# A change to a kernel

A Trainium2 kernel in raw Bass. Each change is traced through the code before it is run; then its result is given, and at the end why.

## The inputs

From the reference program:

~~~python
D_MODEL = 1024
BATCH = 1
SEQ = 1024
DEPTH = 2
N_A = DEPTH // 2
N_B = DEPTH - N_A
RET_HEADS = 4
RET_QK_DIM = D_MODEL // RET_HEADS
RET_V_DIM = 2 * D_MODEL // RET_HEADS
RET_CHUNK = 128
ROPE_BASE = 10000.0
RET_IN_WIDTH = 2 * RET_HEADS * RET_QK_DIM + 2 * RET_HEADS * RET_V_DIM
FOX_HEADS = 16
FOX_HEAD_DIM = D_MODEL // FOX_HEADS
Q_BLOCK = 128
FORGET_BIAS_CENTER = 2.0
D_FF = 4 * D_MODEL
EPS = 1e-6
MAX_POS_OFFSET = 4096
kernel_name = "yoco_retention_forgetting_attention_adaln"
_drawn_inputs = setup_inputs
def setup_inputs(seed: int = 0) -> dict:
    key = jax.random.key(seed)
    ks = jax.random.split(key, 24)
    f32 = jnp.float32
    D = D_MODEL
    def w(k, shape, fan_in, s=1.0):
        return jax.random.normal(k, shape, f32) * (s * fan_in ** -0.5)
    def gain(k, shape):
        return 1.0 + 0.02 * jax.random.normal(k, shape, f32)
    x = jax.random.normal(ks[0], (BATCH, SEQ, D), f32)
    c = jax.random.normal(ks[1], (BATCH, D), f32)
    offset = jax.random.randint(ks[2], (BATCH, 1), 0, MAX_POS_OFFSET, dtype=jnp.int32)
    positions = offset + jnp.arange(SEQ, dtype=jnp.int32)[None, :]
    return {
        "x": x,
        "c": c,
        "positions": positions,
        "norm_mix_gain": gain(ks[3], (DEPTH, D)),
        "norm_mlp_gain": gain(ks[4], (DEPTH, D)),
        "w_ada": w(ks[5], (DEPTH, D, 6 * D), D, 0.5),
        "b_ada": 0.02 * jax.random.normal(ks[6], (DEPTH, 6 * D), f32),
        "w_mlp_in": w(ks[7], (DEPTH, D, D_FF), D),
        "w_mlp_out": w(ks[8], (DEPTH, D_FF, D), D_FF),
        "ret_w_in": w(ks[9], (N_A, D, RET_IN_WIDTH), D),
        "ret_norm_gain": gain(ks[10], (N_A, RET_HEADS, RET_V_DIM)),
        "ret_w_out": w(ks[11], (N_A, RET_HEADS * RET_V_DIM, D), RET_HEADS * RET_V_DIM),
        "kv_norm_gain": gain(ks[12], (D,)),
        "kv_w_ada": w(ks[13], (D, 2 * D), D, 0.5),
        "kv_b_ada": 0.02 * jax.random.normal(ks[14], (2 * D,), f32),
        "kv_w": w(ks[15], (D, 2 * D + FOX_HEADS), D),
        "forget_bias": FORGET_BIAS_CENTER + 0.1 * jax.random.normal(ks[16], (FOX_HEADS,), f32),
        "k_norm_gain": gain(ks[17], (FOX_HEAD_DIM,)),
        "fox_w_in": w(ks[18], (N_B, D, 2 * D), D),
        "q_norm_gain": gain(ks[19], (N_B, FOX_HEAD_DIM)),
        "fox_w_out": w(ks[20], (N_B, D, D), D),
    }
def setup_inputs(seed=0):
    import zlib
    import numpy as np
    out = dict(_drawn_inputs(seed))
    spreads = {}
    factors = {'norm_mix_gain': 7.494,
     'norm_mlp_gain': 4.746,
     'ret_norm_gain': 8.0,
     'kv_norm_gain': 31.413,
     'kv_b_ada': 8.0,
     'forget_bias': 8.0,
     'k_norm_gain': 32.922,
     'q_norm_gain': 32.906}
    for name, (base, spread) in spreads.items():
        noise = np.random.default_rng([zlib.crc32(name.encode()), seed]).standard_normal(out[name].shape)
        drawn = base * np.exp(spread * noise) if base else spread * noise
        out[name] = __import__('jax').numpy.asarray(drawn.astype(out[name].dtype))
    for name, factor in factors.items():
        out[name] = (out[name] * factor).astype(out[name].dtype)
    return out
~~~

## The kernel

This version passes the check below. Parts that the changes do not touch are left out, as marked.

~~~python
from contextlib import ExitStack
import numpy as np
import concourse.bass as bass
from concourse import mybir
ALU = mybir.AluOpType
ACT = mybir.ActivationFunctionType
AX = mybir.AxisListType
F32 = mybir.dt.float32
F32R = mybir.dt.float32r
BF16 = mybir.dt.bfloat16
I32 = mybir.dt.int32
P = 128
D = 1024
S = 1024
KT = D // P
HALF = 512
# ... lines 17 to 21 left out
FOX_HEADS = 16
# ... lines 23 to 27 left out
W_MLP0 = 32
W_FK, W_FV = 64, 68
W_FQ, W_OG = 72, 76
W_FOX = 80
W_MLP1 = 84
# ... lines 33 to 39 stand in the diff
class Tally:
    def __init__(self, sem):
        self.sem, self.n, self.run = sem, 0, 0
    def add(self, ins):
        ins.then_inc(self.sem, 1)
# ... lines 45 to 55 left out
def build(nc, x, vec_a, vec_b, forget_bias, positions, w_ada, kv_w_ada, w_mlp_in, w_mlp_out, ret_w_in,
          ret_w_out, kv_w, fox_w_in, fox_w_out, ret_decay, out):
    with ExitStack() as ctx:
        def sem(name):
            return ctx.enter_context(nc.semaphore(name))
        def sb(name, shape, dt=F32):
            return ctx.enter_context(nc.sbuf_tensor(name, shape, dt))
        def region(nbytes, *layouts):
            base, sets = nc.sbuf_base, []
            for layout in layouts:
                with ExitStack() as scope:
                    sets.append([scope.enter_context(nc.sbuf_tensor(n, s, d)) for n, s, d in layout])
                    assert nc.sbuf_base - base <= nbytes + 64, (layout[0][0], nc.sbuf_base - base)
# ... lines 69 to 81 stand in the diff
            [("z_hi", [P, 4, S], F32R), ("z_lo", [P, 4, S], F32R)],
            [("stage", [P, 6, S], F32), ("cosT", [P, S], F32), ("sinT", [P, S], F32)],
            [("under_stage", [P, 6, S], F32), ("wf_hi", [P, KT, P], F32R), ("wf_lo", [P, KT, P], F32R)])
        w_raw = sb("w_raw", [P, 2, 2048])
        w_hi = sb("w_hi", [P, 2, 2048], F32R)
        w_lo = sb("w_lo", [P, 2, 2048], F32R)
        misc = sb("misc", [P, 5, S])
        rstd = sb("rstd", [P, S])
# ... lines 90 to 96 stand in the diff
        rows_b = sb("rows_b", [67, P])
        ada = sb("ada", [P, 112])
        bias_a = sb("bias_a", [P, 112])
        vec = sb("vec", [P, 67])
        c_act = sb("c_act", [P, KT])
# ... lines 102 to 107 stand in the diff
        sq_out = misc[:, 0:2, :]
        ada_raw = misc[:, 0:2, :]
        ada_acc = misc[:, 2, :]
        y_ret = misc[:, 0:2, :].rearrange("p a (b n) -> p (a b) n", n=HALF)
# ... lines 112 to 121 stand in the diff
        bank = [ps[:, b // 2, b % 2, :] for b in range(8)]
        ada_ps = bank[6]
        stat_ps = pair[0]
        def scratch(name, shape):
            return nc.dram_tensor(name, shape, F32, kind="Internal").ap()
        qk_s = scratch("qk_s", (16, P, S))
        g_s = scratch("g_s", (16, P, S))
        v_s = scratch("v_s", (S, 2 * D))
        fk_s = scratch("fk_s", (8, P, S))
# ... lines 131 to 137 stand in the diff
        w_loaded = [sem(f"w_loaded{i}") for i in range(2)]
        ada_loaded = [sem(f"ada_loaded{i}") for i in range(2)]
        hi_done, lo_done = sem("hi_done"), sem("lo_done")
        w_begun = sem("w_begun")
        a_full, a_free = sem("a_full"), sem("a_free")
        d_full, d_free = sem("d_full"), sem("d_free")
        sq_ready, sq_used, stat_full = sem("sq_ready"), sem("sq_used"), sem("stat_full")
        var_ready, rstd_done = sem("var_ready"), sem("rstd_done")
        xn_ready, h_done, h_hi_done, h_lo_done = (
            sem("xn_ready"), sem("h_done"), sem("h_hi_done"), sem("h_lo_done"))
        dve_step, act_step = sem("dve_step"), sem("act_step")
        vec_ps, vec_sb, c_done, mod_done = sem("vec_ps"), sem("vec_sb"), sem("c_done"), sem("mod_done")
        ada_acc_done, ada_ps_done, ada_read = sem("ada_acc_done"), sem("ada_ps_done"), sem("ada_read")
        angle_ready, trig_done = sem("angle_ready"), sem("trig_done")
        rot_done = sem("rot_done")
        t_full, t_copied = sem("t_full"), sem("t_copied")
        hsq_ready, hsum_full = sem("hsq_ready"), sem("hsum_full")
        hvar_ready, hrstd_done = sem("hvar_ready"), sem("hrstd_done")
        hn_done = sem("hn_done")
        z_ready, z_hi_done, z_lo_done = sem("z_ready"), sem("z_hi_done"), sem("z_lo_done")
        ret_loaded, ret_g_loaded, att_done = sem("ret_loaded"), sem("ret_g_loaded"), sem("att_done")
        score_full, score_done = sem("score_full"), sem("score_done")
        y_full, y_copied, y_squared, y_used = sem("y_full"), sem("y_copied"), sem("y_squared"), sem("y_used")
        ysq_used, yvar_full, yvar_ready, yrstd_done = (
# ... lines 162 to 178 stand in the diff
            return t[:, slot, k * 256 + u * P:k * 256 + (u + 1) * P]
        def out_part(t, slot, m, k):
            return t[:, slot, k * 512 + m * P:k * 512 + (m + 1) * P]
        xin = [stage[:, t, :] for t in range(6)] + [cosT[:], sinT[:]]
        def squared(a):
            return misc[:, 0:2, :] if a else stage[:, 4:6, :]
# ... lines 185 to 187 left out
        def _(sp):
# ... lines 189 to 191 left out
            def load_pair(p, slot, src, first=False):
                if not first:
                    sp.wait_ge(lo_done, p - 1)
                dst = w_raw[:, slot, :].rearrange("p (k m) -> p k m", k=src.shape[1])
                sp.dma_start(dst, src).then_inc(w_loaded[slot], 16)
            def in_pair(w, col):
                return in_w(w)[:, :, bass.ds(col, 256)]
            def out_pair(w, row, j):
                rows = w[bass.ds(row, 512), :].rearrange("(k p) n -> p k n", p=P)
# ... lines 201 to 250 left out
        def _(pool):
# ... lines 252 to 264 left out
            def wait_run(waited, value):
                pool.wait_ge(const_ready, 3)
                pool.wait_ge(waited, value)
# ... lines 268 to 270 left out
            def v_tiles(dst, unit):
                return dst.rearrange("(b p) n -> p b n", p=P)[:, :, bass.ds(unit * P, P)]
# ... lines 273 to 299 left out
            def load_head(h):
                def tiles(src, first, n):
                    return src[bass.ds(first, n)].rearrange("a p n -> p a n")
                pool.dma_start(rq[:], tiles(qk_s, h * 2, 2)).then_inc(ret_loaded, 16)
                pool.dma_start(rk[:], tiles(qk_s, h * 2 + 8, 2)).then_inc(ret_loaded, 16)
# ... lines 305 to 320 left out
            with pool.Fori(0, 2) as i:
                for j in range(4):
                    spill(j, fk_s[bass.ds(i * 4 + j, 1)].rearrange("a p n -> p (a n)"),
                          hn_done, i * 4 + (j + 3))
            with pool.Fori(0, 2) as i:
# ... lines 326 to 376 stand in the diff
        def _(act):
            step = Tally(act_step)
            def prep(p, slot, first=False):
                act.wait_ge(w_loaded[slot], (p // 2) * 16 + 16 if isinstance(p, int) else p * 8 + (16 - 8 * slot))
                if not first:
                    act.wait_ge(w_begun, p)
                nc.scalar.activation(w_hi[:, slot, :], w_raw[:, slot, :], ACT.Copy).then_inc(hi_done, 1)
# ... lines 384 to 390 left out
            def root(a):
                act.wait_ge(stat_full, a + 1)
                nc.scalar.activation(rstd[:], stat_ps, ACT.Ln, bias=EPS).then_inc(var_ready, 1)
                act.wait_ge(var_ready, a + 1)
                nc.scalar.activation(rstd[:], rstd[:], ACT.Exp, scale=-0.5).then_inc(rstd_done, 1)
# ... lines 396 to 438 left out
            with act.Fori(0, RET_HEADS) as h:
                def y_out(hf):
# ... lines 441 to 443 left out
                    for v in range(VT):
                        nc.scalar.activation(y_ret[:, v, :], bank[v], ACT.Copy).then_inc(y_copied, 1)
# ... lines 446 to 454 left out
                    nc.scalar.activation(rstd_ret, rstd_ret, ACT.Exp, scale=-0.5).then_inc(yrstd_done, 1)
                    for v in range(VT):
                        act.wait_ge(z_ready, h * 8 + (4 * hf + v + 1))
                        nc.scalar.activation(z_hi[:, v, hf * HALF:(hf + 1) * HALF], z_ret[:, v % 2, :], ACT.Copy)\
                          .then_inc(z_hi_done, 1)
                y_out(0)
# ... lines 461 to 473 stand in the diff
                        nc.scalar.activation(z_hi[:, j, :], relu_out[:, j % 2, :], ACT.Square)\
                          .then_inc(z_hi_done, 1)
                    prep(s * 4 + (w_base + 3), 1)
                    if not fin:
                        prep(s * 4 + (w_base + 4), 0)
                with act.Fori(0, trips) as s:
                    slice_(s)
                if last:
                    slice_(trips, fin=True)
# ... lines 483 to 489 stand in the diff
                    act.wait_ge(stage_dma[j], i * 16 + slot_base)
                    nc.scalar.activation(stage[:, j, :], pair[(a_base + j) % 2], ACT.Copy).then_inc(a_free, 1)
                def head_squares(i, j):
                    act.wait_ge(a_free, i * 4 + (a_base + j + 1))
                    act.wait_ge(hn_done, i * 4 + (u_base + j + 1))
                    nc.scalar.activation(stage[:, T_SLOT + j % 2, :], stage[:, j, :], ACT.Square)\
                      .then_inc(hsq_ready, 1)
                def head_root(i, j):
                    t = stage[:, T_SLOT + j % 2, :]
                    act.wait_ge(hsum_full, i * 4 + (u_base + j + 1))
                    nc.scalar.activation(t, pair[2 + j % 2], ACT.Ln, bias=EPS).then_inc(hvar_ready, 1)
                    act.wait_ge(hvar_ready, i * 4 + (u_base + j + 1))
                    nc.scalar.activation(t, t, ACT.Exp, scale=-0.5).then_inc(hrstd_done, 1)
# ... lines 503 to 523 left out
            nc.scalar.activation(wf_hi[:, :, 0:FOX_HEADS], wf_raw[:], ACT.Copy).then_inc(wf_hi_done, 1)
            act.wait_ge(a_full, A_FF + 1)
            nc.scalar.activation(misc[0:FOX_HEADS, 0, :], pair[A_FF % 2][0:FOX_HEADS, :], ACT.Identity,
                                 bias=f_bias[:, 0:1]).then_inc(a_free, 1)
# ... lines 528 to 531 left out
            nc.scalar.activation(misc[0:FOX_HEADS, 1, :], misc[0:FOX_HEADS, 1, :], ACT.Ln, bias=1.0)\
              .then_inc(f_ln, 1)
            act.wait_ge(a_full, A_FQ)
            h_high(3, ADA1)
            for j in range(2):
# ... lines 537 to 569 stand in the diff
        @block.vector
        def _(dve):
            step = Tally(dve_step)
            TT, TS, STT = nc.vector.tensor_tensor, nc.vector.tensor_scalar, nc.vector.scalar_tensor_tensor
            def chain(ins):
# ... lines 575 to 580 left out
            def ada_tile(chunk, k):
                dve.wait_ge(ada_loaded[k % 2], chunk * 64 + (16 * (k // 2) + 16))
                if k == 0:
                    ins = TS(ada_acc, ada_raw[:, 0, :], c_act[:, 0:1], None, ALU.mult)
                else:
                    dve.wait_ge(ada_acc_done, chunk * 8 + k)
                    ins = STT(out=ada_acc, in0=ada_raw[:, k % 2, :], scalar=c_act[:, k:k + 1], in1=ada_acc,
                              op0=ALU.mult, op1=ALU.add)
                ins.then_inc(ada_acc_done, 1)
            def ada_columns(chunk):
                dve.wait_ge(ada_ps_done, chunk + 1)
                cols = bass.ds(chunk * 8, 8)
                TT(ada[:, cols], ada_ps[:, 0:8], bias_a[:, cols], ALU.add).then_inc(ada_read, 1)
# ... lines 594 to 698 left out
            with dve.Fori(0, RET_HEADS) as h:
# ... lines 700 to 706 left out
                def z(hf, v):
                    cols = slice(hf * HALF, (hf + 1) * HALF)
# ... lines 709 to 718 left out
                def z_low(hf, v):
                    cols = slice(hf * HALF, (hf + 1) * HALF)
                    n = h * 8 + (4 * hf + v + 1)
                    dve.wait_ge(z_hi_done, n)
                    TT(z_lo[:, v, cols], z_ret[:, v % 2, :], z_hi[:, v, cols].bitcast(F32), ALU.subtract)\
                        .then_inc(z_lo_done, 1)
# ... lines 725 to 736 left out
                z_low(1, 3)
                for m in range(8):
                    if m == 0:
                        prep(h * 2 + (W_RET + 1), 1)
                    if m == 4:
# ... lines 742 to 752 stand in the diff
                        if j % 2 == 0:
                            prep(s * 4 + (w_base + j // 2 + 1), (j // 2 + 1) % 2)
                        dve.wait_ge(a_free, s * 4 + (a_base + j + 1))
                        dve.wait_ge(z_lo_done, s * 4 + (z_base + j - 1))
                        TT(sq_out[:, j % 2, :], relu_out[:, j % 2, :], relu_out[:, j % 2, :], ALU.mult)\
                            .then_inc(z_ready, 1)
                        low(j)
                    for m in range(8):
                        if m == 0:
                            prep(s * 4 + (w_base + 3), 1)
                        if m == 4 and not fin:
                            prep(s * 4 + (w_base + 4), 0)
                        add_job(s * 8 + d_base, m, gate)
                with dve.Fori(0, trips) as s:
                    slice_(s)
                if last:
                    slice_(trips, fin=True)
            def norm(a, b, scale_at, gain_at):
                modulation(b, scale_at, gain_at)
                if a is not None:
# ... lines 773 to 779 stand in the diff
                    STT(out=stage[:, j, :], in0=stage[:, j, :], scalar=vec[:, gain_at:gain_at + 1],
                        in1=stage[:, T_SLOT + j % 2, :], op0=ALU.mult, op1=ALU.mult).then_inc(hn_done, 1)
                with dve.Fori(0, trips) as i:
                    prep(i * 2 + (w_base + 1), 1)
                    prep(i * 2 + (w_base + 2), 0)
# ... lines 785 to 801 left out
            TT(wf_lo[:, :, 0:H16], wf_raw[:], wf_hi[:, :, 0:H16].bitcast(F32), ALU.subtract).then_inc(wf_lo_done, 1)
            f_val, f_soft, f_one, f_sum = (misc[0:H16, n, :] for n in (0, 1, 2, 3))
            dve.wait_ge(a_free, A_FF + 1)
            STT(out=f_soft, in0=f_val, scalar=-1.0, in1=f_val, op0=ALU.mult, op1=ALU.max).then_inc(f_abs, 1)
# ... lines 806 to 808 left out
            nc.vector.tensor_tensor_scan(f_val, f_one, f_soft, 0.0, ALU.mult, ALU.add).then_inc(f_cum, 1)
            dve.wait_ge(f_cum, 1)
            TS(f_soft, f_val, -1.0, None, ALU.mult).then_inc(f_cum, 1)
            for j in range(4):
                dve.wait_ge(stage_dma[j], E_FV)
            norm(None, 3, ADA1 + 8, MIX0_G + 8)
            chain(TS(vec[:, QG:QG + 1], vec[:, QG:QG + 1], float(FOX_DH) ** -0.5, None, ALU.mult))
            for j in range(2):
                dve.wait_ge(stage_dma[T_SLOT + j], T_FQ)
            head_norms(2, W_FQ, A_FQ, 8, QG)
            with dve.Fori(0, 2) as i:
                for j in (0, 2):
                    prep(i * 2 + (W_OG + j // 2 + 1), (j // 2 + 1) % 2)
            with dve.Fori(0, 2) as g:
                with dve.Fori(0, 2) as pp:
                    for par in range(2):
# ... lines 825 to 858 stand in the diff
                    if m == 4:
# ... lines 860 to 866 stand in the diff
            def split_product(outs, hi, lo, b_hi, b_lo, k, last_k, begin, end):
                first, last = k == 0, k == last_k
                for hf in range(2):
                    cols = slice(hf * HALF, (hf + 1) * HALF)
                    m = MM(outs[hf], hi, b_hi[:, k, cols], start=first, stop=False)
# ... lines 872 to 874 left out
                for hf in range(2):
                    cols = slice(hf * HALF, (hf + 1) * HALF)
# ... lines 877 to 879 left out
            def in_unit(p, slot, u, a_job, a_par, h_ready=None):
                if u == 0:
                    pe.wait_ge(lo_done, p + 1)
                pe.wait_ge(a_free, a_job - 1)
                outs = (bank[2 * a_par], bank[2 * a_par + 1])
                for k in range(KT):
                    if h_ready is not None:
                        pe.wait_ge(h_lo_done, h_ready + k + 1)
                    split_product(outs, in_part(w_hi, slot, u, k), in_part(w_lo, slot, u, k), h_hi, h_lo, k,
                                  KT - 1, w_begun if (u == 0 and k == 0) else None, a_full)
            def out_job(p, slot, m, d_job, z_count=None):
                if m % 4 == 0:
                    pe.wait_ge(lo_done, p + 1)
                pe.wait_ge(d_free, d_job + m)
                outs = (bank[4 + 2 * (m % 2)], bank[5 + 2 * (m % 2)])
                for k in range(4):
                    if m == 0 and z_count is not None:
                        pe.wait_ge(z_lo_done, z_count + (k + 1))
                    split_product(outs, out_part(w_hi, slot, m % 4, k), out_part(w_lo, slot, m % 4, k), z_hi, z_lo,
                                  k, 3, w_begun if (m % 4 == 0 and k == 0) else None, d_full)
            def norm_sums(a):
                for n, src in enumerate((rstd[:], squared(a)[:, 0, :], squared(a)[:, 1, :])):
                    if n == 0:
                        pe.wait_ge(sq_used, 5 * a + 5)
                    else:
                        pe.wait_ge(sq_ready, 8 * a + 6 + n)
                    for hf in range(2):
                        cols = slice(hf * HALF, (hf + 1) * HALF)
# ... lines 908 to 919 left out
            nc.tensor.transpose(bank[7][:, 0:112], rows_a[:], ident[0:112, 0:112]).then_inc(vec_ps, 1)
            nc.tensor.transpose(bank[7][:, 128:195], rows_b[:], ident[0:67, 0:67]).then_inc(vec_ps, 1)
# ... lines 922 to 939 left out
            def in_two_units(p, slot, a_job, a_par, h_ready):
                pe.wait_ge(lo_done, p + 1)
                for k in range(KT):
                    pe.wait_ge(h_lo_done, h_ready + k + 1)
                    for u in range(2):
                        par = (a_par + u) % 2
# ... lines 946 to 980 left out
            with pe.Fori(0, RET_HEADS) as h:
# ... lines 982 to 991 left out
                def value(n):
# ... lines 993 to 996 left out
                    last = n in (3, NB - 1)
# ... lines 998 to 1017 left out
                def half_job(m, hf):
                    out_bank = bank[4 + 2 * m + hf]
                    cols = slice(hf * HALF, (hf + 1) * HALF)
# ... lines 1021 to 1039 left out
            def mlp(trips, w_base, a_base, d_base, z_base, h_ready):
                with pe.Fori(0, trips) as s:
                    in_two_units(s * 4 + w_base, 0, s * 4 + a_base, a_base % 2, h_ready)
                    for j in (2, 3):
                        in_unit(s * 4 + (w_base + 1), 1, j % 2, s * 4 + (a_base + j), (a_base + j) % 2)
                    for m in range(8):
                        out_job(s * 4 + (w_base + 2 + m // 4), m // 4, m, s * 8 + d_base, s * 4 + z_base)
            norm_sums(1)
            mlp(8, W_MLP0, A_MLP0, D_MLP0, Z_MLP0, 8)
            def head_sums(u, j):
# ... lines 1050 to 1052 left out
                for hf in range(2):
                    cols = slice(hf * HALF, (hf + 1) * HALF)
# ... lines 1055 to 1069 left out
                in_body(i, W_OG, A_OG, 24)
            pe.wait_ge(a_free, A_MLP1)
            pe.wait_ge(hvar_ready, 16)
            with pe.Fori(0, 2) as g:
                with pe.Fori(0, 2) as pp:
# ... lines 1075 to 1126 stand in the diff
                pe.wait_ge(a_free, A_OUT + t - 1)
                for f in range(KT):
                    if t == 0:
                        pe.wait_ge(d_free, D_END - 8 + f + 2)
                    m = nc.tensor.transpose(pair[(A_OUT + t) % 2][:, f * P:(f + 1) * P], xT[:, f, t * P:(t + 1) * P],
                                            ident[:])
                m.then_inc(a_full, 1)
def kernel(x, c, positions, norm_mix_gain, norm_mlp_gain, w_ada, b_ada, w_mlp_in, w_mlp_out, ret_w_in,
# ... lines 1135 to 1143 left out
    def rows(a):
# ... lines 1145 to 1166 left out
~~~

## The check

Each version is built for the chip and then run in the instruction-level simulator with its race detector on. The run must end, and the outputs must be finite and agree with the reference within bounds. A version can fail by a data race, a semaphore race, a deadlock, NaN or inf, wrong values, a read of memory that it has not written, or a refusal by the build. The simulator fills memory that was never written with NaN and refuses most reads of bytes that still belong to an earlier tile.

## Change 1, to the kernel above

~~~diff
--- before.py
+++ after.py
@@ -33,7 +33,8 @@
 A_QK, A_V, A_G, A_MLP0 = 8, 24, 40, 56
 A_FK, A_FV, A_FF, A_FQ, A_OG, A_MLP1, A_OUT = 88, 96, 104, 105, 113, 121, 153
 D_RET, D_MLP0, D_FOX, D_MLP1, D_END = 0, 32, 96, 112, 176
-Z_RET, Z_MLP0, Z_FOX, Z_MLP1 = 0, 32, 64, 72
+Z_RET, Z_MLP0, Z_FOX, Z_MLP1 = 0, 32, 64, 80
+ZR_MLP1 = 64
 E_QK, E_V, E_G, E_FK, E_FV, E_FQ, E_OG = 16, 80, 80, 144, 176, 176, 208
 T_V, T_FK, T_FV, T_FQ = 16, 144, 144, 208
 ADA0, ADA1, ADAKV = 0, 48, 96
@@ -69,13 +70,13 @@
             sb(f"region_of_{layouts[0][0][0]}", [P, nbytes // 4])
             return sets
         xT = sb("xT", [P, KT, S])
-        (h_hi, h_lo), (rq, rk, rv, rg, rdec, rs), (fq, fk, fv, fog, pt1), (out_stage,) = region(
+        (h_hi, h_lo), (rq, rk, rv, rg, rdec, rs), (fq, fk, fv, fog, pt1, probs_short), (out_stage,) = region(
             64 * 1024,
             [("h_hi", [P, KT, S], F32R), ("h_lo", [P, KT, S], F32R)],
             [("rq", [P, 2, S], F32), ("rk", [P, 2, S], F32), ("rv", [P, 8, RET_DV], F32),
              ("rg", [P, VT, S], F32), ("rdec", [P, S], F32), ("rs", [P, 2, HALF], F32)],
-            [("fq", [P, 2, 2, S], F32), ("fk", [P, 2, 2, S], F32), ("fv", [P, 2, 8, 192], F32),
-             ("fog", [P, S], F32), ("pt1", [P, 8, HALF], F32)],
+            [("fq", [P, 2, 2, S], F32), ("fk", [P, 2, 2, S], F32), ("fv", [P, 2, 8, P], F32),
+             ("fog", [P, S], F32), ("pt1", [P, 8, HALF], F32), ("probs_short", [P, 2, HALF], F32)],
             [("out_stage", [P, 8, S], F32)])
         (z_hi, z_lo), (stage, cosT, sinT), (_, wf_hi, wf_lo) = region(
             32 * 1024,
@@ -90,7 +91,7 @@
         ident = sb("ident", [P, P])
         mean_all = sb("mean_all", [P, P])
         mean_head = sb("mean_head", [P, P])
-        one_col = sb("one_col", [P, 2])
+        one_col = sb("one_col", [P, 1])
         ident_b = sb("ident_b", [P, P], BF16)
         mask_b = sb("mask_b", [P, P], BF16)
         rows_a = sb("rows_a", [112, P])
@@ -102,6 +103,8 @@
         mod = sb("mod", [P, 5, KT])
         gain_now = sb("gain_now", [P, VT])
         neg_max = sb("neg_max", [P, 4])
+        row_sum = sb("row_sum", [P, 4])
+        inv_sum = sb("inv_sum", [P, 4])
         f_bias = sb("f_bias", [FOX_HEADS, 1])
         wf_raw = sb("wf_raw", [P, KT, FOX_HEADS])
         relu_out = misc[:, 2:4, :]
@@ -112,10 +115,9 @@
         y_sq = misc[:, 2, :].rearrange("p (b n) -> p b n", n=HALF)
         z_ret = misc[:, 3, :].rearrange("p (b n) -> p b n", n=HALF)
         rstd_ret = misc[:, 4, 0:HALF]
-        probs = misc[:, 0:2, :]
+        probs_long = misc[:, 0:2, :]
         pt0 = misc[:, 2:4, :].rearrange("p a (b n) -> p (a b) n", n=HALF)
         y_fox = misc[:, 4, :]
-        inv_sum = rstd[:, 0:HALF]
         MIX0_G, MLP_G, KV_G, RET_G, C_AT, KG, QG, FREQ = 0, 16, 32, 40, 56, 64, 65, 66
         ps = ctx.enter_context(nc.psum_tensor("ps", [P, 4, 2, HALF], F32))
         pair = [ps[:, b, :, :].rearrange("p a n -> p (a n)") for b in range(4)]
@@ -131,7 +133,7 @@
         fq_s = scratch("fq_s", (8, P, S))
         og_s = scratch("og_s", (8, P, S))
         fv_s = scratch("fv_s", (S, D))
-        fc_s = scratch("fc_s", (2, FOX_HEADS, S))
+        fc_s = scratch("fc_s", (2, FOX_HEADS, 2, S))
         const_step, const_ready = sem("const_step"), sem("const_ready")
         small_loaded, pos_loaded, wf_loaded = sem("small_loaded"), sem("pos_loaded"), sem("wf_loaded")
         stage_dma = [sem(f"stage_dma{i}") for i in range(8)]
@@ -162,17 +164,27 @@
             sem("ysq_used"), sem("yvar_full"), sem("yvar_ready"), sem("yrstd_done"))
         wf_hi_done, wf_lo_done, wf_zero = sem("wf_hi_done"), sem("wf_lo_done"), sem("wf_zero")
         f_z, f_abs, f_ln, f_cum, f_saved = sem("f_z"), sem("f_abs"), sem("f_ln"), sem("f_cum"), sem("f_saved")
-        aug_ones = sem("aug_ones")
-        fox_loaded = [sem(f"fox_loaded{i}") for i in range(2)]
-        og_loaded, og_used = sem("og_loaded"), sem("og_used")
-        logit_full, max_done, exp_done = sem("logit_full"), sem("max_done"), sem("exp_done")
+        fox_qk_loaded = [sem(f"fox_qk_loaded{i}") for i in range(2)]
+        fox_v_loaded = [sem(f"fox_v_loaded{i}") for i in range(2)]
+        og_loaded = sem("og_loaded")
+        logit_full = [sem("short_logit_full"), sem("long_logit_full")]
+        max_done, exp_done = sem("max_done"), sem("exp_done")
         pt_full, pt_copied = sem("pt_full"), sem("pt_copied")
         pv_full, pv_read = sem("pv_full"), sem("pv_read")
-        inv_done = sem("inv_done")
+        inv_done, norm_done = sem("inv_done"), sem("norm_done")
         out_done = sem("out_done")
         blocks = [(hf, b, max(P * b, HALF * hf), HALF * (hf + 1) - max(P * b, HALF * hf))
                   for hf in range(2) for b in range(4 * hf + 4)]
         NB = len(blocks)
+        fox_steps = [st for r in range(4) for st in ((0, r), (1, 4 + r))] + \
+                    [st for r in range(4) for st in ((1, r), (0, 4 + r))]
+        fox_values = [(0, 0, 7), (1, 1, 4), (1, 0, 7), (0, 1, 4)]
+        def logit_ps(n):
+            return bank[6] if n % 2 == 0 else pair[n // 2 % 2]
+        def pt_ps(n):
+            return bank[5] if n % 2 == 0 else pair[2]
+        def probs(n):
+            return (probs_short if n % 2 == 0 else probs_long)[:, n // 2 % 2, :]
         def in_w(w):
             return w.rearrange("(k p) n -> p k n", p=P)
         def in_part(t, slot, u, k):
@@ -326,51 +338,49 @@
                 for j in range(4):
                     spill_v(T_SLOT + j % 2, v_tiles(fv_s, i * 4 + j), i * 4 + (16 + j + 1))
             pool.wait_ge(f_cum, 2)
-            pool.dma_start(fc_s[0], misc[0:FOX_HEADS, 0, :]).then_inc(f_saved, 16)
-            pool.dma_start(fc_s[1], misc[0:FOX_HEADS, 1, :]).then_inc(f_saved, 16)
+            for side, rows in enumerate(((0, 2), (2, 1))):
+                for n, row in enumerate(rows):
+                    pool.dma_start(fc_s[side, :, n, :], misc[0:FOX_HEADS, row, :]).then_inc(f_saved, 16)
             with pool.Fori(0, 2) as i:
                 for j in range(4):
                     spill(j, fq_s[bass.ds(i * 4 + j, 1)].rearrange("a p n -> p (a n)"),
                           hn_done, i * 4 + (8 + j + 3))
+            for j in range(4):
+                pool.wait_ge(stage_dma[j], E_OG)
             with pool.Fori(0, 2) as i:
                 for j in range(4):
                     spill(j, og_s[bass.ds(i * 4 + j, 1)].rearrange("a p n -> p (a n)"),
                           a_free, i * 4 + (A_OG + j + 1))
-            for j in range(4):
-                pool.wait_ge(stage_dma[j], E_OG + 32)
             for j in range(2):
                 pool.wait_ge(stage_dma[T_SLOT + j], T_FQ)
-            pool.wait_ge(f_saved, 32)
-            nc.gpsimd.memset(fq[64:66, :, :, :], 1.0).then_inc(aug_ones, 1)
-            pool.wait_ge(aug_ones, 1)
-            nc.gpsimd.memset(fk[64:66, :, :, :], 1.0).then_inc(aug_ones, 1)
-            pool.wait_ge(aug_ones, 2)
-            nc.gpsimd.memset(fv[:, :, :, 64:128], 1.0).then_inc(aug_ones, 1)
-            pool.wait_ge(aug_ones, 3)
+            pool.wait_ge(f_saved, 64)
+            pool.wait_ge(a_full, A_MLP1)
             def load_fox(pr, par):
                 for hd in range(2):
                     def head_rows(src):
                         return src[bass.ds(pr, 1), 64 * hd:64 * hd + 64, :].rearrange("a p n -> p (a n)")
-                    done = fox_loaded[par]
+                    def gate_rows(side):
+                        return fc_s[side, bass.ds(pr * 2 + hd, 1), :, :].rearrange("a r n -> (a r) n")
+                    done = fox_qk_loaded[par]
                     pool.dma_start(fq[0:64, par, hd, :], head_rows(fq_s)).then_inc(done, 16)
                     pool.dma_start(fk[0:64, par, hd, :], head_rows(fk_s)).then_inc(done, 16)
-                    pool.dma_start(fq[64:65, par, hd, :], fc_s[0, bass.ds(pr * 2 + hd, 1), :]).then_inc(done, 16)
-                    pool.dma_start(fk[65:66, par, hd, :], fc_s[1, bass.ds(pr * 2 + hd, 1), :]).then_inc(done, 16)
-                    pool.dma_start(fv[:, par, :, 128 * hd:128 * hd + 64],
-                                   fv_s.rearrange("(b p) n -> p b n", p=P)[:, :, bass.ds(pr * P + 64 * hd, 64)])\
-                        .then_inc(done, 16)
+                    pool.dma_start(fq[64:66, par, hd, :], gate_rows(0)).then_inc(done, 16)
+                    pool.dma_start(fk[64:66, par, hd, :], gate_rows(1)).then_inc(done, 16)
+                pool.dma_start(fv[:, par, :, :], v_tiles(fv_s, pr)).then_inc(fox_v_loaded[par], 16)
             def load_og(pr):
                 pool.dma_start(fog[:], og_s[bass.ds(pr, 1)].rearrange("a p n -> p (a n)")).then_inc(og_loaded, 16)
             load_fox(0, 0)
+            load_fox(1, 1)
+            for j in range(4):
+                pool.wait_ge(stage_dma[j], E_OG + 32)
             load_og(0)
-            load_fox(1, 1)
             with pool.Fori(0, 3) as i:
                 for par in range(2):
-                    wait_run(og_used, i * 2 + (par + 1))
-                    load_og(i * 2 + (par + 1))
+                    wait_run(pv_read, i * 8 + (par * 4 + 6))
+                    load_og(i + i + (par + 1))
                     wait_run(pv_full, i * 8 + (par * 4 + 4))
                     load_fox(i * 2 + (par + 2), par)
-            pool.wait_ge(og_used, 7)
+            pool.wait_ge(pv_read, 30)
             load_og(7)
             sum_squares(3)
         @block.scalar
@@ -461,13 +471,13 @@
                 y_out(1)
                 prep(h * 2 + (W_RET + 1), 1)
                 prep(h * 2 + (W_RET + 2), 0)
-            def mlp(trips_from, trips, w_base, a_base, z_base, last=False):
+            def mlp(trips, w_base, a_base, ready_base, last=False):
                 def slice_(s, fin=False):
                     for j in range(4):
                         if j % 2 == 0:
                             prep(s * 4 + (w_base + j // 2 + 1), (j // 2 + 1) % 2)
                         act.wait_ge(a_full, s * 4 + (a_base + j + 1))
-                        act.wait_ge(z_ready, s * 4 + (z_base + j - 1))
+                        act.wait_ge(z_ready, s * 4 + (ready_base + j - 1))
                         nc.scalar.activation(relu_out[:, j % 2, :], pair[(a_base + j) % 2], ACT.Relu)\
                           .then_inc(a_free, 1)
                         act.wait_ge(a_free, s * 4 + (a_base + j + 1))
@@ -483,7 +493,7 @@
             squares(1, lambda k: (d_free, D_MLP0 - 8 + k + 2))
             root(1)
             h_high(1, ADA0 + 24)
-            mlp(0, 8, W_MLP0, A_MLP0, Z_MLP0)
+            mlp(8, W_MLP0, A_MLP0, Z_MLP0)
             def head_norm_phase(trips, w_base, a_base, slot_base, u_base):
                 def evac_head(i, j):
                     act.wait_ge(a_full, i * 4 + (a_base + j + 1))
@@ -537,33 +547,37 @@
                 act.wait_ge(stage_dma[T_SLOT + j], T_FQ)
             head_norm_phase(2, W_FQ, A_FQ, E_FQ, 8)
             in_phase(2, W_OG, A_OG, E_OG, 16, ACT.Sigmoid)
-            def pt_copy(pr16, st):
-                i = st % 8
-                dst = (pt0 if i < 4 else pt1)[:, 0:i + 1, (i % 4) * P:(i % 4 + 1) * P]
-                act.wait_ge(pt_full, pr16 + (st + 1))
-                nc.scalar.activation(dst, pair[2].rearrange("p (b n) -> p b n", n=P)[:, 0:i + 1, :], ACT.Copy)\
+            def pt_copy(pr16, n):
+                blk = fox_steps[n][1]
+                dst = (pt0, pt1)[blk // 4][:, 0:blk + 1, (blk % 4) * P:(blk % 4 + 1) * P]
+                act.wait_ge(pt_full, pr16 + (n + 1))
+                nc.scalar.activation(dst, pt_ps(n).rearrange("p (b n) -> p b n", n=P)[:, 0:blk + 1, :], ACT.Copy)\
                   .then_inc(pt_copied, 1)
             with act.Fori(0, 2) as g:
                 with act.Fori(0, 2) as pp:
                     for par in range(2):
                         pr16 = g * 64 + pp * 32 + par * 16
-                        for st in range(16):
-                            w = P * (st % 8 + 1)
-                            act.wait_ge(max_done, pr16 + (st + 1))
-                            nc.scalar.activation(probs[:, st % 2, 0:w], pair[st % 2][:, 0:w], ACT.Exp,
-                                                 bias=neg_max[:, st % 4:st % 4 + 1]).then_inc(exp_done, 1)
-                            if st:
-                                pt_copy(pr16, st - 1)
+                        for n in range(16):
+                            w = P * (fox_steps[n][1] + 1)
+                            act.wait_ge(max_done, pr16 + (n + 1))
+                            nc.scalar.activation(probs(n)[:, 0:w], logit_ps(n)[:, 0:w], ACT.Exp,
+                                                 bias=neg_max[:, n % 4:n % 4 + 1],
+                                                 accum_out=row_sum[:, n % 4:n % 4 + 1]).then_inc(exp_done, 1)
+                            if n:
+                                pt_copy(pr16, n - 1)
                         pt_copy(pr16, 15)
-                        act.wait_ge(z_ready, g * 4 + pp * 2 + (Z_FOX + par + 1))
-                        nc.scalar.activation(z_hi[:, bass.ds(pp * 2 + par, 1), :].rearrange("p a n -> p (a n)"),
-                                             y_fox, ACT.Copy).then_inc(z_hi_done, 1)
+                        for hf in range(2):
+                            act.wait_ge(pv_read, g * 16 + pp * 8 + (4 * par + hf + 5))
+                            nc.scalar.activation(
+                                z_hi[:, bass.ds(pp * 2 + par, 1), hf * HALF:(hf + 1) * HALF]
+                                .rearrange("p a n -> p (a n)"),
+                                y_fox[:, hf * HALF:(hf + 1) * HALF], ACT.Copy).then_inc(z_hi_done, 1)
                 prep(g * 2 + (W_FOX + 1), 1)
                 prep(g * 2 + (W_FOX + 2), 0)
             squares(3, lambda k: (d_free, D_MLP1 - 8 + k + 2))
             root(3)
             h_high(4, ADA1 + 24)
-            mlp(0, 7, W_MLP1, A_MLP1, Z_MLP1, last=True)
+            mlp(7, W_MLP1, A_MLP1, ZR_MLP1, last=True)
             for t in range(8):
                 act.wait_ge(a_full, A_OUT + t + 1)
                 nc.scalar.activation(out_stage[:, t, :], pair[(A_OUT + t) % 2], ACT.Copy).then_inc(a_free, 1)
@@ -742,11 +756,11 @@
                         prep(h * 2 + (W_RET + 2), 0)
                     add_job(h * 8, m, ADA0 + 16)
             step.end(RET_HEADS)
-            def mlp(trips, w_base, a_base, d_base, z_base, gate, last=False):
+            def mlp(trips, w_base, a_base, d_base, z_base, ready_base, gate, last=False):
                 def slice_(s, fin=False):
                     def low(j):
                         dve.wait_ge(z_hi_done, s * 4 + (z_base + j + 1))
-                        dve.wait_ge(z_ready, s * 4 + (z_base + j + 1))
+                        dve.wait_ge(z_ready, s * 4 + (ready_base + j + 1))
                         TT(z_lo[:, j, :], sq_out[:, j % 2, :], z_hi[:, j, :].bitcast(F32), ALU.subtract)\
                             .then_inc(z_lo_done, 1)
                     for j in range(4):
@@ -773,7 +787,7 @@
                     dve.wait_ge(rstd_done, a + 1)
                 normed(b)
             norm(1, 1, ADA0 + 32, MLP_G)
-            mlp(8, W_MLP0, A_MLP0, D_MLP0, Z_MLP0, ADA0 + 40)
+            mlp(8, W_MLP0, A_MLP0, D_MLP0, Z_MLP0, Z_MLP0, ADA0 + 40)
             def head_norms(trips, w_base, a_base, u_base, gain_at):
                 def apply(u, j):
                     dve.wait_ge(hrstd_done, u + (j + 1))
@@ -825,34 +839,47 @@
                         pr16 = g * 64 + pp * 32 + par * 16
                         pr4 = g * 16 + pp * 8 + par * 4
                         pr = g * 4 + pp * 2 + par
-                        def y_norm(n):
-                            hd, grp = n // 2, n % 2
-                            mine = slice(64 * hd, 64 * hd + 64)
-                            other = slice(64 - 64 * hd, 128 - 64 * hd)
-                            src = bank[6 + n % 2]
+                        def row_max(n):
+                            dve.wait_ge(logit_full[n % 2], pr * 8 + (n // 2 + 1))
+                            w = P * (fox_steps[n][1] + 1)
+                            nc.vector.tensor_reduce(neg_max[:, n % 4:n % 4 + 1], logit_ps(n)[:, 0:w],
+                                                    AX.X, ALU.max, negate=True).then_inc(max_done, 1)
+                        def scale_probs(n):
+                            dve.wait_ge(exp_done, pr16 + (n + 1))
+                            w = P * (fox_steps[n][1] + 1)
+                            inv = inv_sum[:, n % 4:n % 4 + 1]
+                            nc.vector.reciprocal(inv, row_sum[:, n % 4:n % 4 + 1]).then_inc(inv_done, 1)
+                            dve.wait_ge(inv_done, pr16 + (n + 1))
+                            TS(probs(n)[:, 0:w], probs(n)[:, 0:w], inv, None, ALU.mult).then_inc(norm_done, 1)
+                        def y_gate(n):
+                            hd, grp, src = fox_values[n]
+                            mine, cols = slice(64 * hd, 64 * hd + 64), slice(grp * HALF, (grp + 1) * HALF)
                             dve.wait_ge(pv_full, pr4 + (n + 1))
-                            nc.vector.reciprocal(inv_sum[mine, :], src[other, :]).then_inc(inv_done, 1)
-                            dve.wait_ge(inv_done, pr4 + (n + 1))
-                            TT(y_fox[mine, grp * HALF:(grp + 1) * HALF], src[mine, :], inv_sum[mine, :], ALU.mult)\
-                                .then_inc(pv_read, 1)
-                        for st in range(16):
-                            w = P * (st % 8 + 1)
-                            dve.wait_ge(logit_full, pr16 + (st + 1))
-                            nc.vector.tensor_reduce(neg_max[:, st % 4:st % 4 + 1], pair[st % 2][:, 0:w],
-                                                    AX.X, ALU.max, negate=True).then_inc(max_done, 1)
-                            if st in (6, 10, 14):
-                                y_norm(st // 4 - 1)
-                        y_norm(3)
-                        dve.wait_ge(pv_read, pr4 + 6)
-                        dve.wait_ge(og_loaded, pr * 16 + 16)
-                        TT(y_fox, y_fox, fog[:], ALU.mult).then_inc(z_ready, 1)
-                        dve.wait_ge(z_ready, pr + (Z_FOX + 1))
-                        nc.vector.memset(one_col[:, 1:2], 1.0).then_inc(og_used, 1)
-                        dve.wait_ge(z_hi_done, pr + (Z_FOX + 1))
-                        kt = bass.ds(pp * 2 + par, 1)
-                        TT(z_lo[:, kt, :].rearrange("p a n -> p (a n)"), y_fox,
-                           z_hi[:, kt, :].rearrange("p a n -> p (a n)").bitcast(F32), ALU.subtract)\
-                            .then_inc(z_lo_done, 1)
+                            ins = TT(y_fox[mine, cols], bank[src][mine, :], fog[mine, cols], ALU.mult)
+                            ins.then_inc(pv_read, 1)
+                        def z_half(hf):
+                            dve.wait_ge(pv_read, pr4 + (5 + hf))
+                            dve.wait_ge(z_hi_done, pr * 2 + (Z_FOX + hf + 1))
+                            kt, cols = bass.ds(pp * 2 + par, 1), slice(hf * HALF, (hf + 1) * HALF)
+                            TT(z_lo[:, kt, cols].rearrange("p a n -> p (a n)"), y_fox[:, cols],
+                               z_hi[:, kt, cols].rearrange("p a n -> p (a n)").bitcast(F32), ALU.subtract)\
+                                .then_inc(z_lo_done, 1)
+                        row_max(0)
+                        for n in range(16):
+                            if n == 9:
+                                scale_probs(n)
+                                dve.wait_ge(og_loaded, pr * 16 + 16)
+                                y_gate(0)
+                                y_gate(1)
+                                row_max(n + 1)
+                            elif n < 15:
+                                row_max(n + 1)
+                                scale_probs(n)
+                        scale_probs(15)
+                        y_gate(2)
+                        z_half(0)
+                        y_gate(3)
+                        z_half(1)
                 for m in range(8):
                     if m == 0:
                         prep(g * 2 + (W_FOX + 1), 1)
@@ -860,7 +887,7 @@
                         prep(g * 2 + (W_FOX + 2), 0)
                     add_job(g * 8 + D_FOX, m, ADA1 + 16)
             norm(3, 4, ADA1 + 32, MLP_G + 8)
-            mlp(7, W_MLP1, A_MLP1, D_MLP1, Z_MLP1, ADA1 + 40, last=True)
+            mlp(7, W_MLP1, A_MLP1, D_MLP1, Z_MLP1, ZR_MLP1, ADA1 + 40, last=True)
         @block.tensor
         def _(pe):
             MM = nc.tensor.matmul
@@ -1075,52 +1102,64 @@
                     for par in range(2):
                         pr16 = g * 64 + pp * 32 + par * 16
                         pr4 = g * 16 + pp * 8 + par * 4
-                        pe.wait_ge(aug_ones, 3)
                         pe.wait_ge(d_free, g * 8 + (D_FOX + 1))
-                        pe.wait_ge(fox_loaded[par], g * 320 + pp * 160 + 160)
-                        def logits(st):
-                            hd, i = st // 8, st % 8
+                        pe.wait_ge(fox_qk_loaded[par], g * 256 + pp * 128 + 128)
+                        def logits(n):
+                            hd, i = fox_steps[n]
                             w = P * (i + 1)
-                            if st >= 2:
-                                pe.wait_ge(exp_done, pr16 + (st - 1))
+                            last = n - 2 if n % 2 == 0 else n - 4
+                            if last >= 0:
+                                pe.wait_ge(exp_done, pr16 + (last + 1))
+                            dst = logit_ps(n)
                             q = fq[0:66, par, hd, i * P:(i + 1) * P]
                             if w > HALF:
-                                MM(bank[2 * (st % 2)], q, fk[0:66, par, hd, 0:HALF], start=True, stop=True)
+                                MM(dst[:, 0:HALF], q, fk[0:66, par, hd, 0:HALF], start=True, stop=True)
                             c0 = HALF * (i // 4)
-                            MM(pair[st % 2][:, c0:w], q, fk[0:66, par, hd, c0:w], start=True, stop=False)
-                            MM(pair[st % 2][:, w - P:w], ident_b[:], mask_b[:], start=False, stop=True)\
-                                .then_inc(logit_full, 1)
-                        def transposes(st):
-                            pe.wait_ge(exp_done, pr16 + (st + 1))
-                            if st >= 1:
-                                pe.wait_ge(pt_copied, pr16 + st)
-                            for b in range(st % 8 + 1):
-                                m = nc.tensor.transpose(pair[2][:, b * P:(b + 1) * P],
-                                                        probs[:, st % 2, b * P:(b + 1) * P], ident[:])
+                            MM(dst[:, c0:w], q, fk[0:66, par, hd, c0:w], start=True, stop=False)
+                            MM(dst[:, w - P:w], ident_b[:], mask_b[:], start=False, stop=True)\
+                                .then_inc(logit_full[n % 2], 1)
+                        def transposes(n):
+                            pe.wait_ge(norm_done, pr16 + (n + 1))
+                            if n:
+                                pe.wait_ge(pt_copied, pr16 + n)
+                            if n in (1, 9):
+                                pe.wait_ge(pv_read, pr4 + (2 if n == 1 else 4))
+                            for b in range(fox_steps[n][1] + 1):
+                                m = nc.tensor.transpose(pt_ps(n)[:, b * P:(b + 1) * P],
+                                                        probs(n)[:, b * P:(b + 1) * P], ident[:])
                             m.then_inc(pt_full, 1)
                         def values(n):
-                            hd, grp = n // 2, n % 2
-                            pe.wait_ge(pt_copied, pr16 + (4 * n + 4))
+                            hd, grp, dst = fox_values[n]
+                            if n % 2 == 0:
+                                pe.wait_ge(fox_v_loaded[par], g * 32 + pp * 16 + 16)
+                            pe.wait_ge(pt_copied, pr16 + (7 if n == 0 else 8 if n == 1 else 15 if n == 2 else 16))
                             pe.wait_ge(pv_read, pr4 + (n + 1))
                             pt = (pt0, pt1)[grp]
                             nb = 4 * grp + 4
                             for b in range(nb):
                                 c = max(0, P * (b - 4 * grp))
-                                m = MM(bank[6 + n % 2][:, c:HALF], fv[:, par, b, 64 * hd:64 * hd + P], pt[:, b, c:HALF],
+                                m = MM(bank[dst][:, c:HALF], fv[:, par, b, :], pt[:, b, c:HALF],
                                        start=b == 0, stop=b == nb - 1)
                             m.then_inc(pv_full, 1)
                         logits(0)
                         logits(1)
-                        for st in range(16):
-                            transposes(st)
-                            if st + 2 < 16:
-                                logits(st + 2)
-                            if st in (4, 8, 12):
-                                values(st // 4 - 1)
-                        pe.wait_ge(pt_copied, pr16 + 16)
+                        logits(3)
+                        for rnd in range(8):
+                            short, long = 2 * rnd, 2 * rnd + 1
+                            transposes(short)
+                            if rnd < 7:
+                                logits(short + 2)
+                            transposes(long)
+                            if rnd < 6:
+                                logits(long + 4)
+                            if rnd == 3:
+                                values(0)
+                                values(1)
+                        values(2)
                         values(3)
+                pe.wait_ge(pv_read, g * 16 + 18)
                 for m in range(8):
-                    out_job(g * 2 + (W_FOX + m // 4), m // 4, m, g * 8 + D_FOX, g * 4 + Z_FOX)
+                    out_job(g * 2 + (W_FOX + m // 4), m // 4, m, g * 8 + D_FOX)
             norm_sums(3)
             mlp(8, W_MLP1, A_MLP1, D_MLP1, Z_MLP1, 32)
             for t in range(8):
~~~

### Trace

1. The diff in order.
 - Constants: `Z_MLP1` 72→80, new `ZR_MLP1 = 64`.
 - Region: `fv` narrows to [P,2,8,P], and `probs_short` is added.
 - `one_col` shrinks, `row_sum`/`inv_sum` are added, `probs` becomes `probs_long`, and `fc_s` gains an axis.
 - Semaphores: separate q/k and v loads, two `logit_full`, new `norm_done`. `aug_ones` and `og_used` go.
 - Tables: `fox_steps`, `fox_values`, `logit_ps` (bank 6, pairs 0/1), `pt_ps` (bank 5, pair 2).
 - Pool: gate rows saved with ones, memsets removed, loads reordered.
 - ACT: exp with `accum_out`, `z_hi` by halves, mlp signature.
 - DVE: row maxima, probability scaling, gating, `z_lo` by halves.
 - PE: new step order, and `out_job` of the fox phase called without `z_count`.

2. Region space: fq 16384 + fk 16384 + fv 2·8·128·4 = 8192 + fog 4096 + pt1 16384 + probs_short 4096 = 65536 bytes, exactly 64 KiB. It fits.

3. Do the gate rows still give c_i − c_j? Side 0 saves rows 0 and 2 (`f_val`, `f_one`), side 1 rows 2 and 1 (`f_one`, the negated sum). The product is c·1 + 1·(−c). `f_one` is read by the scan before `f_cum` reaches 2. Four DMAs give 64, as `f_saved` is awaited. Rows 64:66 of fq and fk are therefore written without the memsets.

4. Load counts. A `load_fox` makes 8 q/k DMAs, 128 counts, and each parity loads twice per g. PE waits g·256+pp·128+128, which is 128, 256, 384, 512. V waits 16, 32, 48, 64. Reloading waits for all four `pv_full` of the pair, which follow every logit and value matmul. Overwriting h is guarded by `a_full` ≥ 121, the last OG job.

5. Logit banks. Even n uses bank 6 with w ≤ 512; odd n uses pair 0 or 1 with w 640..1024. Reuse distances are 2 and 4: `logits(2)` waits `exp_done` 1, `logits(5)` waits 2, `logits(15)` waits 12. Each is the exponent of the last user. At a new pair, `transposes(15)` has already waited `norm_done` 16. Each `logit_full` gets 8 per pair, matching `pr * 8 + (n // 2 + 1)`.

6. Could banks 4, 5 or 7 collide? `pv_read` carries an offset of 2, since the earlier code waited `pr4 + 6` for four reads.
 - `transposes(1)` writes banks 4/5 after `pv_read` ≥ pr4+2, the previous pair's four reads.
 - `values(0)` and `values(1)` wait pr4+1 and pr4+2; the latter also waits `pt_copied` 8, so ACT has left bank 4.
 - `transposes(8)` uses bank 5, while DVE reads bank 4 for `y_gate(1)`.
 - `transposes(9)` takes bank 4 only at pr4+4.
 - `values(2)` waits pr4+3 for bank 7.
 All are ordered.

7. Do DVE and PE block each other at n = 9? DVE does `scale_probs(9)`, then waits `pv_full` from `values(0)`/`values(1)`, which PE issued in round 3 needing copies 7 and 8, the V load and the previous pair's `pv_read`. PE's `transposes(9)` needs `norm_done` 10, already issued. `fog` is loaded after the earlier pair's pr4+6. No cycle.

8. Probability buffers: slot n//2%2 is reused at n+4. Before exp(n), ACT has done `pt_copy(n-2)`, so the transposes of n−4 are complete. `row_sum` slot n%4 is rewritten after `max_done` n+1, behind the reciprocal of n−4. `pt0` is rewritten at n = 8 after `pt_full`, behind `values(0)` in PE order; the Trainium skill's TensorE page states that matmuls complete in program order.

9. Counts for the z buffers. Fox now adds 2 per pair to `z_hi_done` and `z_lo_done`: 64+16 = 80 = `Z_MLP1`. It adds none to `z_ready`, which stays at 64 = `ZR_MLP1`. `z_half(0)` waits pr·2+65, `z_half(1)` pr·2+66; both agree with ACT's increments. ACT's half 0 waits pr4+5 (gates 0,1,2), half 1 waits pr4+6.

10. What orders the output projection's reads of `z_hi` and `z_lo`? In `out_job` the only such wait is `if m == 0 and z_count is not None: pe.wait_ge(z_lo_done, z_count + (k + 1))`. The fox call was `..., g * 8 + D_FOX, g * 4 + Z_FOX)` and is now `..., g * 8 + D_FOX)`, so that wait goes. In its place stands `pe.wait_ge(pv_read, g * 16 + 18)`.

11. At g = 0, the last pair has pp = 1, par = 1, pr4 = 12. `y_gate(3)` raises `pv_read` to 12+6 = 18, releasing PE. The same value 18 releases ACT: g·16+8+(4+1+5) = 18, after which ACT writes `z_hi[:, 3, 512:1024]`. DVE's `z_half(1)` then waits `z_hi_done` 72 and writes `z_lo[:, 3, 512:1024]`. Both writes come after the increment that PE waited for.

12. Does another PE wait cover them? `lo_done` ≥ 81 concerns prep 80. DVE issues it before the fox loop, as the i = 1, j = 2 trip gives `W_OG + 2 + 1 + 1` = 80. The `d_free` waits of m = 0 and 1 are 96 and 97; the fox loop entry already needed 97. So nothing there depends on the halves. `split_product` takes only `begin` and `end` semaphores; its hidden lines are not guessed at.

13. Extent of the hole. Kt 0..2 are complete: their z_half instructions precede DVE's later `y_gate(3)`, and each waited ACT's copy. Kt 3 half 0 is likewise before `y_gate(3)`. Only kt 3, half 1 is open, in both `z_hi` and `z_lo`. PE's m = 0, k = 3, hf = 1 matmuls read exactly those bytes. Earlier k matmuls take time, but time is no order. At g = 1 the same happens with 34.

14. Weighing: buffer sizes, banks, slots, counts and loads close. The unclosed access is the projection's read of the final half tile in `z_hi` and `z_lo` against ACT's and DVE's writes, on every schedule unordered. Wrong values could follow on unlucky timing, but the race detector should report the missing order first. The forecast is a data race at the first fox output projection.

Verdict before the run: it fails with a data race (chance of passing: 6 in 100).

### Result

The version failed with a data race.

~~~text
RaceCondition: Single-core race (core 0)
READ(z_hi) without proper synchronization with prior op WRITE(z_hi) which is Activation instruction #631, but this READ is only synchronized with Activation instructions through #630.
Prior Instruction I-2369 : ACT Activation out=[dt.float32r@z_hi_set:R[Activation_tmp_2367][[4096, 128], [1, 512]]] in=[dt.float32@misc_set+4608:[[5120, 128], [1, 512]], 0, 1, 0] func=ActivationFunctionType.Copy  update:S[z_hi_done]++1
Current Instruction I-7548 :  PE Matmult out=[dt.float32@ps_set+2560:[[4096, 128], [1, 512]]] in=[dt.float32r@z_hi_set+3584:[[4096, 128], [1, 512]], dt.float32r@w_hi_set+1536:[[4096, 128], [1, 128]]] start_tensor_calc=False stop_tensor_calc=False tile_size=(128, 128) tile_position=(0, 0) 
~~~

## Trying a fix

Steps 10, 11 and 13 found it: source `misc_set+4608` is `y_fox`'s second half, `z_hi_set+3584` is kt 3, half 1, and `ps_set+2560` is bank 5, m = 0. PE must wait for the group's eighth `z_lo_done`, which follows both writes, not for `pv_read`.

~~~diff
--- before.py
+++ after.py
@@ -1158,5 +1158,5 @@
                         values(2)
                         values(3)
-                pe.wait_ge(pv_read, g * 16 + 18)
+                pe.wait_ge(z_lo_done, g * 8 + (Z_FOX + 8))
                 for m in range(8):
                     out_job(g * 2 + (W_FOX + m // 4), m // 4, m, g * 8 + D_FOX)
~~~

Counts 72 and 80 are reached only after `z_half(1)` of each group's last pair. That instruction waits for ACT's `z_hi_done` and for `pv_read` at 18 or 34, so the bank reads stay ordered too. Neither ACT nor DVE needs the projection to get there, so no cycle forms, and no space changes. The remaining risk is a second fault behind the first, in the reordered loads, banks or left-out lines; the recount found none. Chance of passing: 85 in 100.

The patched version passed the check.

The run confirms that the `z_lo_done` wait closes the race and that no second fault stops the simulated run; the patched version was not run on a chip. The patch cures the fault. It gives up a possible overlap: the m = 0 matmuls on tiles 0 to 2 could start before the last half tile is finished. The wait inside `out_job`, scaled to two counts per tile for the fox call alone, would be another place to mend. The `pv_read` wait would then have to stay, since the m = 0 matmuls write bank 4, which `y_gate(3)` reads.

## Why change 1 failed

A consumer must be ordered after the last write that it reads, and a wait on a count that also releases that write does not give this order. Before the change `out_job` received `g * 4 + Z_FOX` and waited for each tile's `z_lo_done`. DVE raised that only after waiting for `z_hi_done`, so one wait ordered both buffers. The change dropped it and waits for `pv_read` instead, which `y_gate(3)` raises before the last half tile is written to either buffer. The Trainium skill's architecture page calls unsynchronised access a real hazard. Matmuls for k = 0 to 2 run first, so whether a chip reads stale data is unclear.

The trace in hindsight. The forecast was right. Steps 10, 11 and 13 decided it, and they hold. Step 12 rests partly on left-out lines of `split_product`, which it says it does not guess at; the message confirms that nothing there orders the copy. Step 6 infers the offset of 2 in `pv_read` from earlier code, as the lines that raise it are not printed. The patched version keeps the bank, load, slot and counter changes of steps 2 to 9, and its run met no fault in them in the simulator.

To carry over. When a change replaces a consumer's wait on finished data by a wait on another semaphore, find the instruction that raises it to that value and check that every write of the data comes before it, rather than being released by it, or that another wait of the consumer orders the write.
